# A change to a kernel

A Trainium2 kernel in Tile. Each change is traced through the code before it is run; then its result is given, and at the end why.

## The inputs

From the reference program:

~~~python
D_MODEL = 1024
BATCH = 1
SEQ = 1024
DEPTH = 2
SC_GROUPS = 8
SC_WIDTH = 512
SC_WIDTH_CONV = 3
CF_GROUPS = 8
CF_WIDTH = 512
CF_WIDTH_CONV = 31
EV_IN = 3 * SC_WIDTH + 2 * CF_WIDTH
EV_OUT_IN = SC_WIDTH + CF_WIDTH
LRU_HEADS = 8
LRU_WIDTH = 512
LRU_BLOCK = LRU_WIDTH // LRU_HEADS
LRU_CONV = 4
LRU_C = 8.0
DIL_PATTERNS = ((128, 1), (512, 4), (2048, 16))
N_DIL_GROUPS = len(DIL_PATTERNS)
DIL_HEADS = 4
DIL_HEAD_DIM = 64
DIL_OUT = DIL_HEADS * DIL_HEAD_DIM
DIL_QKV = N_DIL_GROUPS * DIL_OUT
ATTN_BLOCK = 128
OD_IN = 2 * LRU_WIDTH + 3 * DIL_QKV
OD_OUT_IN = LRU_WIDTH + DIL_OUT
D_FF = 2816
FFN_CONV = 3
N_EVEN = (DEPTH + 1) // 2
N_ODD = DEPTH // 2
EPS = 1e-6
kernel_name = "hybrid_conv_lru_dilated_trunk"
_drawn_inputs = setup_inputs
def setup_inputs(seed: int = 0) -> dict:
    key = jax.random.key(seed)
    ks = iter(jax.random.split(key, 40))
    f32 = jnp.float32
    def nrm(shape, fan_in):
        return jax.random.normal(next(ks), shape, f32) * (fan_in ** -0.5)
    def gain(shape):
        return 1.0 + 0.05 * jax.random.normal(next(ks), shape, f32)
    def bias(shape):
        return 0.01 * jax.random.normal(next(ks), shape, f32)
    u = jax.random.uniform(next(ks), (N_ODD, LRU_WIDTH), f32, minval=0.9, maxval=0.999)
    a0 = u ** (1.0 / LRU_C)
    lam = jnp.log(a0) - jnp.log1p(-a0)
    return {
        "x": jax.random.normal(next(ks), (BATCH, SEQ, D_MODEL), f32),
        "mix_norm_g": gain((DEPTH, D_MODEL)),
        "ffn_norm_g": gain((DEPTH, D_MODEL)),
        "ev_w_in": nrm((N_EVEN, D_MODEL, EV_IN), D_MODEL),
        "ev_sc_conv_w": nrm((N_EVEN, SC_WIDTH_CONV, SC_WIDTH), SC_WIDTH_CONV),
        "ev_cf_conv_w": nrm((N_EVEN, CF_WIDTH_CONV, CF_WIDTH), CF_WIDTH_CONV),
        "ev_cf_conv_b": bias((N_EVEN, CF_WIDTH)),
        "ev_cf_ln_g": gain((N_EVEN, CF_WIDTH)),
        "ev_cf_ln_b": bias((N_EVEN, CF_WIDTH)),
        "ev_w_out": nrm((N_EVEN, EV_OUT_IN, D_MODEL), EV_OUT_IN),
        "od_w_in": nrm((N_ODD, D_MODEL, OD_IN), D_MODEL),
        "od_lru_conv_w": nrm((N_ODD, LRU_CONV, LRU_WIDTH), LRU_CONV),
        "od_lru_conv_b": bias((N_ODD, LRU_WIDTH)),
        "od_lru_wa": nrm((N_ODD, LRU_HEADS, LRU_BLOCK, LRU_BLOCK), LRU_BLOCK),
        "od_lru_ba": bias((N_ODD, LRU_WIDTH)),
        "od_lru_wx": nrm((N_ODD, LRU_HEADS, LRU_BLOCK, LRU_BLOCK), LRU_BLOCK),
        "od_lru_bx": bias((N_ODD, LRU_WIDTH)),
        "od_lru_lam": lam,
        "od_q_norm_g": gain((N_ODD, DIL_HEAD_DIM)),
        "od_k_norm_g": gain((N_ODD, DIL_HEAD_DIM)),
        "od_w_out": nrm((N_ODD, OD_OUT_IN, D_MODEL), OD_OUT_IN),
        "ffn_w_gate": nrm((DEPTH, D_MODEL, D_FF), D_MODEL),
        "ffn_w_up": nrm((DEPTH, D_MODEL, D_FF), D_MODEL),
        "ffn_conv_w": nrm((DEPTH, FFN_CONV, D_FF), FFN_CONV),
        "ffn_conv_b": bias((DEPTH, D_FF)),
        "ffn_w_down": nrm((DEPTH, D_FF, D_MODEL), D_FF),
    }
def setup_inputs(seed=0):
    import zlib
    import numpy as np
    out = dict(_drawn_inputs(seed))
    spreads = {}
    factors = {'ev_cf_conv_b': 4.472,
     'ev_cf_ln_b': 8.0,
     'od_lru_conv_b': 2.811,
     'od_lru_ba': 64.0,
     'od_lru_bx': 55.104,
     'od_q_norm_g': 8.0,
     'od_k_norm_g': 8.0,
     'ffn_conv_b': 8.0}
    for name, (base, spread) in spreads.items():
        noise = np.random.default_rng([zlib.crc32(name.encode()), seed]).standard_normal(out[name].shape)
        drawn = base * np.exp(spread * noise) if base else spread * noise
        out[name] = __import__('jax').numpy.asarray(drawn.astype(out[name].dtype))
    for name, factor in factors.items():
        out[name] = (out[name] * factor).astype(out[name].dtype)
    return out
~~~

## The kernel

This version passes the check below. Parts that the changes do not touch are left out, as marked.

~~~python
import math
from contextlib import ExitStack
import numpy as np
import concourse.bass as bass
import concourse.tile as tile
from concourse import mybir
from concourse._compat import with_exitstack
F32 = mybir.dt.float32
F32R = mybir.dt.float32r
AF = mybir.ActivationFunctionType
ALU = mybir.AluOpType
AX = mybir.AxisListType
P = 128
D = 1024
S = 1024
NT = S // P
KD = D // P
EPS = 1e-6
NEG = -1.0e30
DFF = 2816
NF = DFF // P
DIL = ((128, 1), (512, 4), (2048, 16))
NH = 4
DH = 64
_C = {}
# ... lines 26 to 33 left out
NPAR = _n
U_EVIN, U_EVOUT = 0, 20
U_F = (28, 28 + 66 + 26 + 6)
U_LRU = 28 + 66
U_QKV = U_LRU + 8
U_ODOUT = U_QKV + 18
NU = U_F[1] + 66
@with_exitstack
def trunk(ctx, tc, x, wpk, par, wgate, masks, ident, out):
    nc = tc.nc
    cpool = ctx.enter_context(tc.tile_pool(name="cpool", bufs=1))
    hpool = ctx.enter_context(tc.tile_pool(name="hpool", bufs=8))
    xpool = ctx.enter_context(tc.tile_pool(name="xpool", bufs=2))
    npool = ctx.enter_context(tc.tile_pool(name="npool", bufs=1))
    dpool = ctx.enter_context(tc.tile_pool(name="dpool", bufs=1, space=bass.MemoryType.DRAM))
    uid = [0]
    def nm(s):
        uid[0] += 1
        return f"{s}_{uid[0]}"
    def h_tile():
        return hpool.tile([P, 4, 512], F32R, tag="hT", name=nm("hT"))
    def g_tile(dt=F32):
        return E["g"].tile([P, 1024], dt, tag="g", name=nm("g"))
    def x_tile(a, b):
        return xpool.tile([P, a, b], F32, tag="x", name=nm("x"))
    E = {}
    def e_tile(dt=F32):
        return E["e"].tile([P, 1024], dt, tag="e", name=nm("e"))
    def mm_tile():
        return E["mm"].tile([P, 1024], F32, tag="mm", name=nm("mm"))
    def tr_tile(shape):
        return E["tr"](shape)
    def open_w(st):
        E["w"] = st.enter_context(tc.tile_pool(name=nm("wp"), bufs=8, reuse_waits="tile"))
        E["r"] = st.enter_context(tc.tile_pool(name=nm("rp"), bufs=2, reuse_waits="tile"))
        E["g"] = st.enter_context(tc.tile_pool(name=nm("gp"), bufs=8, reuse_waits="tile"))
    def open_e(st):
        E["e"] = st.enter_context(tc.tile_pool(name=nm("ep"), bufs=7, reuse_waits="tile"))
        E["t"] = lambda: e_tile()[:, 0:512]
    def t_tile():
        return E["t"]()
    def open_ffn(st):
        for key, bufs in (("hx", 6), ("s", 6), ("r2", 2), ("tp", 5)):
            E[key] = st.enter_context(tc.tile_pool(name=nm(key + "p"), bufs=bufs, reuse_waits="tile"))
        E["t"] = lambda: E["tp"].tile([P, 512], F32, tag="tp", name=nm("tp"))
        E["u"] = st.enter_context(
            tc.tile_pool(name=nm("up"), bufs=6, space=bass.MemoryType.PSUM, reuse_waits="tile"))
        open_tr(st, 2)
    def hx_tile():
        return E["hx"].tile([P, 4, 512], F32R, tag="hx", name=nm("hx"))
    def u_tile():
        return E["u"].tile([P, 512], F32, tag="u", name=nm("u"))
    def open_psum(st, mm_bufs, tr_bufs):
        E["mm"] = st.enter_context(
            tc.tile_pool(name=nm("mmp"), bufs=mm_bufs, space=bass.MemoryType.PSUM, reuse_waits="tile"))
        open_tr(st, tr_bufs)
    def open_tr(st, tr_bufs):
        trp = st.enter_context(
            tc.tile_pool(name=nm("trp"), bufs=tr_bufs, space=bass.MemoryType.PSUM, reuse_waits="tile"))
        E["tr"] = lambda shape: trp.tile(shape, F32, tag="tr", name=nm("tr"))
    idt = cpool.tile([P, P], F32, name="idt")
    parm = cpool.tile([P, NPAR], F32, name="parm")
    msk = cpool.tile([P, 3, P], F32, name="msk")
    one1 = cpool.tile([P, P], F32, name="one1")
    nhalf = cpool.tile([P, 8], F32, name="nhalf")
    ecst = cpool.tile([P, 4], F32, name="ecst")
    stw, ste = ExitStack(), ExitStack()
    open_w(stw)
    open_e(ste)
    open_psum(ste, 3, 2)
    raws = {}
    def raw_tile():
        return E["r"].tile([P, 1024], F32, tag="raw", name=nm("raw"))
    def fetch(u):
        raw = raw_tile()
        nc.sync.dma_start(raw, wpk[u])
        return raw
    def w_tile():
        return E["w"].tile([P, 1024], F32R, tag="w", name=nm("w"))
    last_lo = [None]
    def split(raw, alloc, parts=(slice(0, 1024),)):
        hi, lo = alloc(), alloc()
        for p in parts:
            nc.scalar.copy(hi[:, p], raw[:, p])
            last_lo[0] = nc.vector.tensor_sub(lo[:, p], raw[:, p], hi[:, p].bitcast(F32))
        return hi, lo
    def load_w(u, alloc=w_tile):
        raw = raws.pop(u) if u in raws else fetch(u)
        return split(raw, alloc, cuts) if u == U_EVIN else split(raw, alloc)
    xs = [x_tile(KD, 512) for _ in range(2)]
    nc.scalar.dma_start(parm[:, 0:32], par[:, 0:32])
    raw0 = raws[U_EVIN] = raw_tile()
# ... lines 126 to 130 left out
    for i in range(1, 8):
        hf, c = i // 4, slice(2 * (i % 4), 2 * (i % 4) + 2)
        nc.sync.dma_start(xs[hf][:, c, :], x[hf, :, c, :])
        if i == 3:
            raws[U_EVIN + 1] = fetch(U_EVIN + 1)
    nc.sync.dma_start(idt, ident)
    nc.sync.dma_start(parm[:, 32:], par[:, 32:])
    nc.sync.dma_start(msk, masks)
# ... lines 139 to 141 left out
    def pc(name, i=0):
        c = _C[name] + i
        return parm[:, c:c + 1]
    xscr = [dpool.tile([2, P, KD, 512], F32, name=f"xscr{i}") for i in range(3)]
    fscr = [dpool.tile([NF, P, 1024], F32, name=f"fscr{i}") for i in range(2)]
    vscr = dpool.tile([2, S, 256], F32, name="vscr")
    ascr = dpool.tile([2, S, 264], F32, name="ascr")
    class Pair:
        def __init__(self):
            self.t = [[h_tile() for _ in range(2)] for _ in range(2)]
        def hi(self, k):
            return self.t[0][k // 4][:, k % 4, :]
        def lo(self, k):
            return self.t[1][k // 4][:, k % 4, :]
    def mm(o, l, r, st, sp):
        nc.tensor.matmul(o, lhsT=l, rhs=r, start=st, stop=sp)
    def colvec(sm, nt, scale):
        pv = tr_tile([P, nt])
        for T in range(nt):
            mm(pv[:, T:T + 1], sm[:, T * P:(T + 1) * P], one1[:, 0:1], True, True)
        rs = cpool.tile([P, nt], F32, tag=f"rs{nt}", bufs=4, name=nm("rs"))
        nc.vector.tensor_scalar(rs, pv, scale, EPS, ALU.mult, ALU.add)
        nc.gpsimd.tensor_tensor(rs, rs, nhalf[:, :nt], ALU.pow)
        return rs
    def diag(dg, rs, nt):
        for T in range(nt):
            nc.vector.tensor_scalar(dg[:, T * P:(T + 1) * P], idt, rs[:, T:T + 1], None, ALU.mult)
    class Norm:
        def __init__(self, n, xs):
            self.n, self.xs, self.acc, self.rs, self.dg, self.br = n, xs, {}, {}, {}, None
        def gain(self, c):
            return pc("ng", 8 * self.n + c)
        def stat(self, hf, c):
            xk = self.xs[hf][:, c, :]
            if hf not in self.acc:
                self.acc[hf] = npool.tile([P, 512], F32, tag="acc", name=nm("acc"))
                nc.scalar.activation(self.acc[hf], xk, AF.Square)
            else:
                sq = t_tile()
                nc.scalar.activation(sq, xk, AF.Square)
                nc.gpsimd.tensor_add(self.acc[hf], self.acc[hf], sq)
        def prep(self, hf):
            self.rs[hf] = rs = colvec(self.acc[hf], 4, 1.0 / D)
            self.dg[hf] = t_tile()
            diag(self.dg[hf], rs, 4)
        def spread(self, hf):
            ps = tr_tile([P, 512])
            mm(ps, one1, self.dg[hf][:, 0:512], True, True)
            if self.br is None:
                self.br = npool.tile([P, 1024], F32, tag="br", name=nm("br"))
            nc.scalar.copy(self.br[:, hf * 512:(hf + 1) * 512], ps)
        def part(self, hi, lo, src, scale=None):
            if scale is None:
                nc.scalar.copy(hi, src)
                nc.vector.tensor_sub(lo, src, hi.bitcast(F32))
            else:
                nc.scalar.activation(hi, src, AF.Identity, scale=scale)
                nc.vector.scalar_tensor_tensor(lo, src, scale, hi.bitcast(F32), ALU.mult, ALU.subtract)
    class Plain(Norm):
        def __init__(self, n, xs):
            super().__init__(n, xs)
            self.hT = [Pair(), None]
        def put(self, hf, c):
            if self.hT[hf] is None:
                self.hT[hf] = Pair()
            h = self.hT[hf]
            self.part(h.hi(c), h.lo(c), self.xs[hf][:, c, :], self.gain(c))
    class Fast(Norm):
        def __init__(self, n, xs):
            super().__init__(n, xs)
            self.op = {}
        def tiles(self, name):
            if name not in self.op:
                a = hx_tile if name in ("T1", "T2", "T3") else h_tile
                self.op[name] = (a(), a())
            return self.op[name]
        def split(self, name, k, src, scale=None):
            hi, lo = self.tiles(name)
            self.part(hi[:, k, :], lo[:, k, :], src, scale)
        def put(self, hf, c):
            k, low = c % 4, c < 4
            x0, x1 = self.xs[0], self.xs[hf]
            g = self.gain(c)
            if hf == 0:
                self.split("B11" if low else "B21", k, x0[:, c, :], g)
            elif low:
                t1 = x0[:, k, :]
                nc.vector.tensor_sub(t1, x1[:, k, :], t1)
                nc.scalar.activation(t1, t1, AF.Identity, scale=g)
                self.split("T1", k, t1)
            else:
                t = x0[:, k, :]
                b22 = t_tile()
                nc.scalar.activation(b22, x1[:, c, :], AF.Identity, scale=g)
                nc.vector.tensor_sub(t, b22, t)
                self.split("T2", k, t)
                t3 = x1[:, k, :]
                self.split("B22", k, b22)
                nc.vector.scalar_tensor_tensor(t3, t3, self.gain(k), b22, ALU.mult, ALU.subtract)
                self.split("T3", k, t3)
                t4 = x0[:, c, :]
                nc.vector.scalar_tensor_tensor(t4, t4, g, t, ALU.mult, ALU.subtract)
                self.split("T4", k, t4)
    def in_part(ps, w, hT, hf, hook):
        wh, wl = w
        h = hT[hf]
        o = ps[:, hf * 512:(hf + 1) * 512]
        for k in range(KD):
            hook(k)
            c = slice(k * P, (k + 1) * P)
            mm(o, wh[:, c], h.hi(k), k == 0, False)
            mm(o, wl[:, c], h.hi(k), False, False)
            mm(o, wh[:, c], h.lo(k), False, k == KD - 1)
    def in_full(ps, w, hT):
        wh, wl = w
        for k in range(KD):
            c = slice(k * P, (k + 1) * P)
            for hf in range(2):
                o = ps[:, hf * 512:(hf + 1) * 512]
                mm(o, wh[:, c], hT[hf].hi(k), k == 0, False)
                mm(o, wh[:, c], hT[hf].lo(k), False, False)
            for hf in range(2):
                o = ps[:, hf * 512:(hf + 1) * 512]
                mm(o, wl[:, c], hT[hf].hi(k), False, k == KD - 1)
    def in_first(units, norm, hooks):
        pss, ws = [], []
        for hf in range(2):
            for i, u in enumerate(units):
                if hf == 0:
                    ws.append(load_w(u))
                    pss.append(mm_tile())
                in_part(pss[i], ws[i], norm.hT, hf, lambda k: hooks.get((hf, i, k), lambda: None)())
        return pss
    def in_unit(u, hT):
        w = load_w(u)
        ps = mm_tile()
        in_full(ps, w, hT)
        return ps
    def out_pair(xs, hf, cp, parts):
        ps = mm_tile()
        n = len(parts)
        t = slice(hf * 512, (hf + 1) * 512)
        for i, ((ah, al), (wh, wl)) in enumerate(parts):
            for cc in range(2):
                c = slice((2 * cp + cc) * P, (2 * cp + cc + 1) * P)
                o = ps[:, cc * 512:(cc + 1) * 512]
                mm(o, wh[:, c], ah[:, t], i == 0, False)
                mm(o, wh[:, c], al[:, t], False, False)
                mm(o, wl[:, c], ah[:, t], False, i == n - 1)
        xv = xs[hf][:, 2 * cp:2 * cp + 2, :]
        nc.vector.tensor_add(xv, xv, ps.rearrange("p (a b) -> p a b", a=2))
    def conv_rest(t, src, ws, n):
        for j in range(1, n):
            nc.vector.scalar_tensor_tensor(t[:, j:], src[:, :S - j], ws(n - 1 - j), t[:, j:], ALU.mult, ALU.add)
    def rows4():
        t = [h_tile().rearrange("p (a b) c -> p a (b c)", b=2) for _ in range(2)]
        return [t[j // 2][:, j % 2, :] for j in range(4)]
    def r_tile():
        return g_tile(F32R)
    def spill(xs, n):
        def f(hf, c):
            nc.sync.dma_start(xscr[n][hf, :, c, :], xs[hf][:, c, :])
        return f
    class Weights:
        def __init__(self, u):
            raw = E["r2"].tile([P, 2, 1024], F32, tag="raw", name=nm("raw"))
            nc.sync.dma_start(raw, wpk[u:u + 2].rearrange("u p c -> p u c"))
            self.s = {"A11": raw[:, 0, 0:512], "A12": raw[:, 0, 512:1024],
                      "A21": raw[:, 1, 0:512], "A22": raw[:, 1, 512:1024]}
        SUMS = {"S1": ("A21", "A22", ALU.add), "S2": ("S1", "A11", ALU.subtract),
                "S4": ("A12", "S2", ALU.subtract), "S3": ("A21", "A11", ALU.subtract)}
        def get(self, name):
            if name not in self.s:
                a, b, op = self.SUMS[name]
                self.s[name] = t_tile()
                nc.vector.tensor_tensor(self.s[name], self.s[a], self.s[b], op)
            w = E["s"].tile([P, 2, 512], F32R, tag="s", name=nm("s"))
            nc.scalar.copy(w[:, 0, :], self.s[name])
            nc.vector.tensor_sub(w[:, 1, :], self.s[name], w[:, 0, :].bitcast(F32))
            return w
    def product(bank, w, b, first):
        bh, bl = b
        for k in range(4):
            c = slice(k * P, (k + 1) * P)
            for j, (l, r) in enumerate(((w[:, 0, c], bh), (w[:, 0, c], bl), (w[:, 1, c], bh))):
                nc.tensor.matmul(bank, lhsT=l, rhs=r[:, k, :], start=first and k + j == 0,
                                 stop=k == 3 and j == 2, skip_group_check=True)
    def gate_up(layer, f, norm):
        w, op, br = Weights(U_F[layer] + 2 * f), norm.op, norm.br
        X, Y, Z = u_tile(), u_tile(), u_tile()
        ws = x_tile(4, 1024)
        g, t, a = ws[:, 0, :], ws[:, 1, :], ws[:, 0, :]
        s1, s5, s6 = ws[:, 2, 0:512], ws[:, 2, 512:1024], ws[:, 3, 0:512]
        lo, hi = slice(0, 512), slice(512, 1024)
        product(X, w.get("A11"), op["B11"], True)
        nc.scalar.copy(s1, X)
        yield
        product(Y, w.get("A12"), op["B21"], True)
        nc.vector.tensor_add(g[:, lo], s1, Y)
        yield
        product(Z, w.get("S1"), op["T1"], True)
        nc.scalar.copy(s5, Z)
        yield
        product(X, w.get("S2"), op["T2"], False)
        nc.scalar.copy(s6, X)
        yield
        product(Z, w.get("S4"), op["B22"], False)
        nc.vector.tensor_add(g[:, hi], s6, Z)
        nc.vector.tensor_mul(g, g, norm.br)
        nc.scalar.activation(t, g, AF.Identity, bias=pc(f"fb{layer}", f), scale=pc(f"fw{layer}", 44 + f))
        conv_rest(t, g, lambda i: pc(f"fw{layer}", 22 * i + f), 3)
        nc.scalar.activation(t, t, AF.Silu)
        nc.vector.tensor_mul(t, t, norm.br)
        yield
        product(X, w.get("S3"), op["T3"], False)
        nc.vector.tensor_add(s5, s5, X)
        yield
        product(X, w.get("A22"), op["T4"], False)
        nc.vector.tensor_mul(a[:, lo], t[:, lo], X)
        nc.vector.tensor_mul(a[:, hi], t[:, hi], s5)
        nc.sync.dma_start(fscr[layer][f], a)
        yield
    PASSES = ([(0, c) for c in range(6)], [(0, 6), (0, 7)] + [(1, c) for c in range(4)],
              [(1, c) for c in range(4, 8)])
    def ffn(layer, norm, xin, make, between):
        gen = {f: gate_up(layer, f, norm) for f in range(NF)}
        order = [0, 0, 1, 1, 0, 1, 0, 0, 0, 1, 0, 1, 1]
        for f in range(2, NF):
            order += [f, f - 1] + [f] * 5
        order.append(NF - 1)
        for n, f in enumerate(order):
            next(gen[f])
            if n == 5:
                norm.prep(1)
            elif n == 6:
                norm.spread(1)
        xs, done = {}, None
        for pi, keys in enumerate(PASSES):
            halves = sorted({hf for hf, _ in keys})
            for hf in halves:
                if hf not in xs:
                    xs[hf] = x_tile(KD, 512)
                    for cp in range(4):
                        c = slice(2 * cp, 2 * cp + 2)
                        nc.sync.dma_start(xs[hf][:, c, :], xin[hf, :, c, :])
            banks = [u_tile() for _ in keys]
            nw, na = P * len(keys), 512 * len(halves)
            runs = []
            for hf, c in keys:
                if runs and runs[-1][1] == c:
                    runs[-1][1] = c + 1
                else:
                    runs.append([c, c + 1])
            for f in range(NF):
                if pi == 2 and f == 5:
                    between(done)
                raw = E["r2"].tile([P, 2048], F32, tag="raw", name=nm("raw"))
                o = 0
                for c0, c1 in runs:
                    n = (c1 - c0) * P
                    nc.sync.dma_start(raw[:, o:o + n], wpk[U_F[layer] + 44 + f, :, c0 * P:c1 * P])
                    o += n
                nc.sync.dma_start(raw[:, o:o + na], fscr[layer][f, :, halves[0] * 512:halves[0] * 512 + na])
                al = h_tile if pi == 0 and f < 2 else hx_tile
                wh, wl = [al().rearrange("p a b -> p (a b)")[:, 0:nw + na] for _ in range(2)]
                nc.scalar.copy(wh, raw[:, 0:nw + na])
                nc.vector.tensor_sub(wl, raw[:, 0:nw + na], wh.bitcast(F32))
                for j, (hf, c) in enumerate(keys):
                    cs = slice(j * P, (j + 1) * P)
                    t0 = nw + (hf - halves[0]) * 512
                    ts = slice(t0, t0 + 512)
                    mm(banks[j], wh[:, cs], wh[:, ts], f == 0, False)
                    mm(banks[j], wh[:, cs], wl[:, ts], False, False)
                    mm(banks[j], wl[:, cs], wh[:, ts], False, f == NF - 1)
            if done is None:
                done = make(xs)
            for j, (hf, c) in enumerate(keys):
                nc.vector.tensor_add(xs[hf][:, c, :], xs[hf][:, c, :], banks[j])
                done(hf, c)
        return done
    def mixer0(xs, norm, hooks):
        hT = norm.hT
        us, taps, ptaps = [], [], []
        NPT = 9
        def cf_evac(j, pa, pg):
            sg, t = e_tile(), g_tile()
            nc.vector.tensor_mul(sg, norm.br, pg)
            nc.scalar.activation(sg, sg, AF.Sigmoid)
            nc.gpsimd.tensor_mul(sg, sg, norm.br)
            nc.vector.tensor_mul(t, sg, pa)
            u = e_tile()
            nc.scalar.activation(u, t, AF.Identity, bias=pc("cfb", j), scale=pc("cfw", 4 * 30 + j))
            us.append(u)
            def dve(s):
                return lambda: nc.vector.scalar_tensor_tensor(
                    u[:, s:], t[:, :S - s], pc("cfw", 4 * (30 - s) + j), u[:, s:], ALU.mult, ALU.add)
            box = {}
            def pool(s):
                def f():
                    w = pc("cfw", 4 * (30 - s) + j)
                    if s == 1:
                        box["a"] = g_tile()
                        nc.gpsimd.memset(box["a"][:, 0:1], 0.0)
                        nc.scalar.activation(box["a"][:, 1:], t[:, :S - 1], AF.Identity, scale=w)
                    else:
                        tmp = e_tile()
                        nc.scalar.activation(tmp[:, s:], t[:, :S - s], AF.Identity, scale=w)
                        nc.gpsimd.tensor_add(box["a"][:, s:], box["a"][:, s:], tmp[:, s:])
                return f
            ptaps.extend(pool(s) for s in range(1, NPT + 1))
            taps.extend(dve(s) for s in range(NPT + 1, 31))
            taps.append(lambda: nc.vector.tensor_add(u, u, box["a"]))
        def run(n, m):
            for _ in range(min(m, len(ptaps))):
                ptaps.pop(0)()
            for _ in range(min(n, len(taps))):
                taps.pop(0)()
        cf = [U_EVIN + i for i in range(8)]
        pa0, pg0, pa1 = in_first(cf[:3], norm, hooks)
# ... lines 461 to 472 left out
        for j in range(4):
            u = U_EVIN + 8 + 3 * j
            pcv = in_unit(u, hT)
            c = e_tile()
            nc.vector.tensor_mul(c, norm.br, pcv)
            nc.gpsimd.tensor_mul(c, c, norm.br)
            run(6, 3)
            px = in_unit(u + 1, hT)
            nc.vector.tensor_mul(c, c, px)
            t = e_tile()
            nc.scalar.activation(t, c, AF.Identity, scale=pc("scw", 8 + j))
            conv_rest(t, c, lambda i: pc("scw", 4 * i + j), 3)
            nc.gpsimd.tensor_mul(t, t, norm.br)
# ... lines 486 to 492 left out
        def out_sc(i):
            out_pair(xs, i // 4, i % 4, parts)
        def colsum(on, sm):
            ps = mm_tile()
            for hf in range(2):
                s = slice(hf * 512, (hf + 1) * 512)
                mm(ps[:, s], on, sm[:, s], True, True)
            return ps
# ... lines 501 to 506 left out
        sq = e_tile()
# ... lines 508 to 516 left out
        for T in (1, 2, 3):
            out_sc(T)
        rs = colvec(sq, 8, 1.0 / 512.0)
        dg = e_tile()
        diag(dg, rs, 8)
        for T in (4, 5):
# ... lines 523 to 532 left out
        for T in (6, 7):
            out_sc(T)
        return [(ycf[k], load_w(U_EVOUT + 4 + k)) for k in range(4)]
    def lru(norm):
        hT = norm.hT
        lam = parm[:, _C["lam"]:_C["lam"] + 4]
        sp = cpool.tile([P, 4], F32, name="sp")
        ab = cpool.tile([P, 4], F32, name="ab")
        z = cpool.tile([P, 4], F32, name="zz")
        z2 = cpool.tile([P, 4], F32, name="z2")
# ... lines 543 to 560 left out
        def conv(j, px):
            xc = xca[:, j, :]
            xb = e_tile()
            nc.vector.tensor_mul(xb, norm.br, px)
            nc.scalar.activation(xc, xb, AF.Identity, bias=pc("lrb", j), scale=pc("lrw", 12 + j))
            conv_rest(xc, xb, lambda i: pc("lrw", 4 * i + j), 4)
            return xc, split(xc, lambda: e_tile(F32R))
# ... lines 568 to 585 left out
        def recip(r, ix, rc):
            for q in range(4):
                s = slice(q * 256, (q + 1) * 256)
                nc.vector.tensor_scalar(rc[:, s], r[:, s], 1.0, None, ALU.add)
                nc.vector.reciprocal(rc[:, s], rc[:, s])
        def scan(r, ix, rc):
            nc.scalar.activation(r, r, AF.Sqrt)
            nc.vector.scalar_tensor_tensor(r, r, 2.0, rc, ALU.mult, ALU.mult)
            nc.gpsimd.tensor_mul(ix, ix, r)
            nc.vector.tensor_scalar(rc, rc, 2.0, -1.0, ALU.mult, ALU.add)
            nc.vector.tensor_tensor_scan(r, rc, ix, 0.0, ALU.mult, ALU.add)
            return r
# ... lines 598 to 617 left out
    def attention(ys, norm1, st):
        hT = norm1.hT
        sp_ = st.enter_context(tc.tile_pool(name="attsb", bufs=2, reuse_waits="tile"))
        pS = st.enter_context(tc.tile_pool(name="pS", bufs=2, space=bass.MemoryType.PSUM, reuse_waits="tile"))
        pT_ = st.enter_context(tc.tile_pool(name="pT", bufs=2, space=bass.MemoryType.PSUM, reuse_waits="tile"))
        pM = st.enter_context(tc.tile_pool(name="pM", bufs=2, space=bass.MemoryType.PSUM, reuse_waits="tile"))
        def small(shape, tag, bufs=4, dt=F32):
            return sp_.tile(shape, dt, tag=tag, bufs=bufs, name=nm(tag))
        def pt_tile(shape):
            return pT_.tile(shape, F32, tag="pt", name=nm("pt"))
        def project(g, which, consume):
# ... lines 629 to 631 left out
            for tt in range(4):
                ps = pM.tile([P, 2, 256], F32, tag="pm", name=nm("pq"))
                for q in range(2):
                    T = 2 * tt + q
# ... lines 636 to 652 left out
        def undefer():
            while defer:
                defer.pop(0)()
        def rstd(T):
            return norm1.rs[T // 4][:, T % 4:T % 4 + 1]
        def scaled(tt, dv, ps):
            for q in range(2):
                nc.scalar.activation(dv[:, q, :], ps[:, q, :], AF.Identity, scale=rstd(2 * tt + q))
# ... lines 661 to 677 left out
                def turn():
                    qf = qn.rearrange("p a b -> p (a b)")
                    tp = pt_tile([P, 2, 2, P])
                    for pr in range(2):
                        for q in range(2):
                            nc.tensor.transpose(
                                tp[:, pr, q, :], qf[:, q * 256 + pr * P:q * 256 + (pr + 1) * P], idt)
                    for pr in range(2):
                        src = tp[:, pr].rearrange("p q t -> p (q t)").rearrange("p (i r) -> p r i", r=d)
                        n = 256 // d
                        dv = dst[pr].rearrange("p (r i) -> p r i", r=d)[:, :, tt * n:(tt + 1) * n]
                        nc.scalar.activation(dv, src, AF.Identity, scale=gcol)
# ... lines 690 to 693 left out
            def consume(tt, ps):
                if g == 0:
                    dv = dst[tt // 2].rearrange("p (b c) -> p b c", c=256)[:, 2 * (tt % 2):2 * (tt % 2) + 2, :]
                    scaled(tt, dv, ps)
                else:
                    vs = small([P, 2, 256], "k2", 3)
                    scaled(tt, vs, ps)
                    nc.sync.dma_start(
                        vscr[g - 1, tt * 256:(tt + 1) * 256, :].rearrange("(q p) c -> p q c", p=P), vs)
# ... lines 703 to 716 left out
        def qkv(g, box):
            box["v"] = [g_tile(), g_tile()]
            kq = x_tile(4, 1024)
            box["k"], box["q"] = [kq[:, 0, :], kq[:, 1, :]], [kq[:, 2, :], kq[:, 3, :]]
            yield from v_proj(g, box["v"])
            yield from qk_proj(g, 1, box["k"])
            yield from qk_proj(g, 0, box["q"])
        def blocks(g):
            d = DIL[g][1]
            L = S // d
            if g == 2:
                return [(m * P, 1) for m in range(8)]
            return [(r * L + b * P, 2 if b else 1) for r in range(d) for b in range(L // P)]
        def attend(g, box, bi, consume):
# ... lines 731 to 733 left out
            def scores():
                sc = t["sc"] = pS.tile([P, 2, 2, 256], F32, tag="S", name=nm("S"))
# ... lines 736 to 759 left out
            def turn():
                sm = t["sm"]
                pT = t["pT"] = small([P, 2, 4, P], "pT", 2)
                for kk in range(nk):
                    tp = pt_tile([P, 4, P])
                    for h in range(NH):
                        nc.tensor.transpose(tp[:, h, :], sm[:, h, kk * P:(kk + 1) * P], idt)
                    if kk == 0:
                        nc.scalar.copy(pT[:, kk], tp)
                    else:
                        nc.vector.tensor_copy(pT[:, kk], tp)
            def values():
                o = t["sc"][:, 0].rearrange("p a b -> p (a b)")[:, 0:256]
                pT, res = t["pT"], t["res"]
                for h in range(NH):
                    for kk in range(nk):
                        vb = bi - (nk - 1) + kk
                        c = (vb % 4) * 256 + h * DH
                        mm(o[:, h * DH:(h + 1) * DH], pT[:, kk, h, :], vs[vb // 4][:, c:c + DH],
                           kk == 0, kk == nk - 1)
                nc.scalar.copy(res[:, 0:256], o)
                return consume(bi, res)
            return scores, turn, values
        qgs = cpool.tile([P, 1], F32, name="qgs")
        nc.vector.tensor_scalar(qgs, pc("qg"), DH ** -0.5, None, ALU.mult)
        def spill_att(g):
            d = DIL[g][1]
            def f(bi, res):
                dst = ascr[g - 1]
                if g == 1:
                    r, b = bi // 2, bi % 2
                    nc.sync.dma_start(dst.rearrange("(b i r) c -> b r i c", i=P, r=d)[b, r], res)
                else:
                    for rr in range(2):
                        nc.sync.dma_start(dst.rearrange("(i r) c -> r i c", r=d)[2 * bi + rr],
                                          res[rr * 64:(rr + 1) * 64, :])
            return f
        def run(gen, n=1):
            for _ in range(n):
                if next(gen, 0) == 0:
                    return False
            return True
        def weave(att, gen):
            att[0][0]()
            for i in range(8):
# ... lines 805 to 822 left out
        xs = {}
        def reload(hf, after):
            xs[hf] = x_tile(KD, 512)
            nc.vector.tensor_copy(xs[hf][:, 0:KD:2, 0:1].rearrange("p a b -> p (a b)"), after)
            for cp in range(4):
                c = slice(2 * cp, 2 * cp + 2)
                nc.sync.dma_start(xs[hf][:, c, :], xscr[1][hf, :, c, :])
# ... lines 830 to 835 left out
        R = {}
        def fetch_R(T):
            R[T] = small([P, 2, 264], "R", 2)
            nc.sync.dma_start(R[T], ascr[:, T * P:(T + 1) * P, :].rearrange("g p c -> p g c"))
        at = {}
        def combine(bi, res):
            rg = R[bi]
            M = small([P, 4], "M")
# ... lines 844 to 856 left out
            for g in range(3):
                nc.gpsimd.tensor_mul(vw[g], vw[g], e[:, g, :].unsqueeze(2).broadcast_to([P, 4, DH]))
            nc.gpsimd.tensor_add(vw[0], vw[0], vw[1])
            nc.vector.tensor_add(vw[0], vw[0], vw[2])
            if bi % 2 == 0:
                at[bi // 2] = E["g"].tile([P, 4, 256], F32R, tag="g", name=nm("at"))
            aq = at[bi // 2]
            o = slice((bi % 2) * P, (bi % 2 + 1) * P)
            def turn():
                tp = pt_tile([P, 2, P])
                for c in range(2):
                    nc.tensor.transpose(tp[:, c, :], rg[:, 0, c * P:(c + 1) * P], idt)
                nc.scalar.copy(aq[:, 0:2, o], tp)
                nc.vector.tensor_sub(aq[:, 2:4, o], tp, aq[:, 0:2, o].bitcast(F32))
            return turn
        def out_lru(hf, c):
            ps = pM.tile([P, 512], F32, tag="pm", name=nm("pl"))
            t = slice(hf * 512, (hf + 1) * 512)
            cs = slice(c * P, (c + 1) * P)
            for i, ((ah, al), (wh, wl)) in enumerate(plru):
                mm(ps, wh[:, cs], ah[:, t], i == 0, False)
                mm(ps, wh[:, cs], al[:, t], False, False)
                mm(ps, wl[:, cs], ah[:, t], False, i == 3)
            nc.vector.tensor_add(xs[hf][:, c, :], xs[hf][:, c, :], ps)
        def out_att(q, cp):
            ps = pM.tile([P, 2, 256], F32, tag="pm", name=nm("pa"))
            for cc in range(2):
                cs = slice((2 * cp + cc) * P, (2 * cp + cc + 1) * P)
                for i, (wh, wl) in enumerate(patt):
                    mm(ps[:, cc, :], wh[:, cs], at[q][:, i, :], i == 0, False)
                    mm(ps[:, cc, :], wh[:, cs], at[q][:, 2 + i, :], False, False)
                    mm(ps[:, cc, :], wl[:, cs], at[q][:, i, :], False, i == 1)
            xv = xs[q // 2][:, 2 * cp:2 * cp + 2, (q % 2) * 256:(q % 2 + 1) * 256]
            nc.vector.tensor_add(xv, xv, ps)
        norm = Fast(3, xs)
        keep = spill(xs, 2)
        E["tr"] = pt_tile
        E["t"] = lambda: small([P, 512], "k2", 3)
        att = [attend(0, box[0], bi, combine) for bi in range(8)]
        nmx, tn = {}, {}
# ... lines 897 to 901 left out
        for n in range(10):
# ... lines 903 to 914 left out
            for fn, *a in f[1:]:
                fn(*a)
            if n in (7, 8):
                for c in range(4 * (n - 7), 4 * (n - 7) + 4):
                    keep(0, c)
                    norm.stat(0, c)
                    norm.put(0, c)
            if 1 <= n <= 8:
                tn[n - 1] = att[n - 1][2]()
            if 2 <= n <= 9:
                tn[n - 2]()
            if n == 9:
                norm.prep(0)
        for cp in range(4):
            out_att(3, cp)
            if cp == 0:
                norm.spread(0)
            for c in (2 * cp, 2 * cp + 1):
                keep(1, c)
                norm.stat(1, c)
        return norm
    norm = Plain(0, xs)
    for hf in range(2):
        for c in range(KD):
            norm.put(hf, c)
    for c in range(KD):
        norm.stat(0, c)
    def second():
        norm.spread(0)
        for c in range(KD):
            norm.stat(1, c)
    parts = mixer0(xs, norm, {(0, 2, 4): lambda: norm.prep(0), (1, 0, 0): second,
                              (1, 1, 4): lambda: norm.prep(1), (1, 2, 2): lambda: norm.spread(1)})
    norm2 = Fast(2, xs)
    keep = spill(xs, 0)
    for hf in range(2):
        for cp in range(4):
            out_pair(xs, hf, cp, parts)
            if (hf, cp) == (1, 0):
                norm2.prep(0)
            elif (hf, cp) == (1, 1):
                norm2.spread(0)
            for c in (2 * cp, 2 * cp + 1):
                keep(hf, c)
                norm2.stat(hf, c)
                if hf == 0:
                    norm2.put(hf, c)
    ste.close()
    stw.close()
    def ffn_phase(layer, norm, make, between):
        st = ExitStack()
        open_ffn(st)
        for c in range(KD):
            norm.put(1, c)
        ffn(layer, norm, xscr[2 * layer], make, between)
        st.close()
    box = {}
    def to_mixer1(xs):
        n, keep = Plain(1, xs), spill(xs, 1)
        box["n"] = n
        def f(hf, c):
            keep(hf, c)
            n.stat(hf, c)
            n.put(hf, c)
        return f
    def between0(done):
        box["n"].prep(0)
        box["n"].spread(0)
    ffn_phase(0, norm2, to_mixer1, between0)
    norm = box["n"]
    stw, ste = ExitStack(), ExitStack()
    open_w(stw)
    open_e(ste)
    open_psum(ste, 3, 2)
    ys = lru(norm)
    ste.close()
    st = ExitStack()
    norm = attention(ys, norm, st)
    st.close()
    stw.close()
    def to_out(xs):
        return lambda hf, c: nc.sync.dma_start(out[hf, :, c, :], xs[hf][:, c, :])
    ffn_phase(1, norm, to_out, lambda done: None)
def _stationary(w):
    k, n = w.shape
    return w.reshape(k // P, P, n // P, P).transpose(2, 1, 0, 3).reshape(n // P, P, k)
def _moving(w):
    return w.reshape(w.shape[0] // P, P, w.shape[1])
def _chan(v):
    v = v.reshape(-1, v.shape[-1] // P, P)
    return v.transpose(2, 0, 1).reshape(P, -1)
def _pack(a):
# ... lines 1007 to 1012 left out
    units += list(_moving(a["ev_w_out"][0]))
    def ffn(l):
        g, u = _stationary(a["ffn_w_gate"][l]), _stationary(a["ffn_w_up"][l])
        r = []
        for f in range(NF):
            r += [g[f], u[f]]
        return r + list(_moving(a["ffn_w_down"][l]))
    units += ffn(0)
    w = a["od_w_in"][0]
    units += list(_stationary(w[:, :1024]))
# ... lines 1023 to 1027 left out
    units += list(_moving(a["od_w_out"][0]))
    units += ffn(1)
    wpk = np.stack(units)
    par = np.concatenate(
        [_chan(a["mix_norm_g"]), _chan(a["ffn_norm_g"]), _chan(a["ev_sc_conv_w"][0]), _chan(a["ev_cf_conv_w"][0]), _chan(a["ev_cf_conv_b"]),
         _chan(a["ev_cf_ln_g"]), _chan(a["ev_cf_ln_b"]), _chan(a["od_lru_conv_w"][0]),
         _chan(a["od_lru_conv_b"]), _chan(a["od_lru_ba"]), _chan(a["od_lru_bx"]), _chan(a["od_lru_lam"]),
         np.tile(a["od_q_norm_g"][0], 2)[:, None], np.tile(a["od_k_norm_g"][0], 2)[:, None],
# ... lines 1036 to 1042 left out
    wg = wg.reshape(P, 1024)
    q = np.arange(P)[:, None]
    k = np.arange(P)[None, :]
    m = np.zeros((P, 3, P), np.float32)
    m[:, 0] = np.where(k >= q, 0.0, NEG)
    m[:, 1] = np.where(k <= q, 0.0, NEG)
    m[:, 2] = np.where((k <= q) & (k // 64 == q // 64), 0.0, NEG)
    x = a["x"][0].reshape(2, 512, KD, P).transpose(0, 3, 2, 1)
    return {"x": x, "wpk": wpk, "par": par, "wgate": wg, "masks": m,
            "ident": np.eye(P, dtype=np.float32)}
def kernel(**inputs):
# ... lines 1054 to 1058 left out
    for name, a in packed.items():
        a = np.ascontiguousarray(a)
        arrays[f"in_{name}_dram"] = a
        args.append(nc.dram_tensor(f"in_{name}_dram", a.shape, F32, kind="ExternalInput").ap())
    args.append(nc.dram_tensor("out_0_dram", (2, P, KD, 512), F32, kind="ExternalOutput").ap())
# ... lines 1064 to 1068 left out
~~~

## The check

Each version is built for the chip and then run in the instruction-level simulator with its race detector on. The run must end, and the outputs must be finite and agree with the reference within bounds. A version can fail by a data race, a semaphore race, a deadlock, NaN or inf, wrong values, a read of memory that it has not written, or a refusal by the build. The simulator fills memory that was never written with NaN and refuses most reads of bytes that still belong to an earlier tile. Tile gives a tile its slot at its first write; tiles of one tag take their slots in the order in which the code first writes them, while other ready work may be reordered; a deadlock over slots is found when the kernel is built.

## Change 1, to the kernel above

~~~diff
--- before.py
+++ after.py
@@ -73,14 +73,19 @@
     def t_tile():
         return E["t"]()
     def open_ffn(st):
-        for key, bufs in (("hx", 6), ("s", 6), ("r2", 2), ("tp", 5)):
-            E[key] = st.enter_context(tc.tile_pool(name=nm(key + "p"), bufs=bufs, reuse_waits="tile"))
+        for key, bufs, side in (("hx", 4, "left"), ("hy", 2, "right"), ("tp", 6, "right")):
+            E[key] = st.enter_context(tc.tile_pool(name=nm(key + "p"), bufs=bufs, side=side, reuse_waits="tile"))
         E["t"] = lambda: E["tp"].tile([P, 512], F32, tag="tp", name=nm("tp"))
         E["u"] = st.enter_context(
             tc.tile_pool(name=nm("up"), bufs=6, space=bass.MemoryType.PSUM, reuse_waits="tile"))
         open_tr(st, 2)
-    def hx_tile():
-        return E["hx"].tile([P, 4, 512], F32R, tag="hx", name=nm("hx"))
+    def open_gate(st):
+        for key, bufs in (("r2", 2), ("s", 6)):
+            E[key] = st.enter_context(tc.tile_pool(name=nm(key + "p"), bufs=bufs, side="left", reuse_waits="tile"))
+    def open_down(st):
+        E["rd"] = st.enter_context(tc.tile_pool(name=nm("rdp"), bufs=5, side="left", reuse_waits="tile"))
+    def hx_tile(key="hx"):
+        return E[key].tile([P, 4, 512], F32R, tag=key, name=nm(key))
     def u_tile():
         return E["u"].tile([P, 512], F32, tag="u", name=nm("u"))
     def open_psum(st, mm_bufs, tr_bufs):
@@ -165,7 +170,7 @@
         return rs
     def diag(dg, rs, nt):
         for T in range(nt):
-            nc.vector.tensor_scalar(dg[:, T * P:(T + 1) * P], idt, rs[:, T:T + 1], None, ALU.mult)
+            nc.scalar.activation(dg[:, T * P:(T + 1) * P], idt, AF.Identity, scale=rs[:, T:T + 1])
     class Norm:
         def __init__(self, n, xs):
             self.n, self.xs, self.acc, self.rs, self.dg, self.br = n, xs, {}, {}, {}, None
@@ -179,7 +184,7 @@
             else:
                 sq = t_tile()
                 nc.scalar.activation(sq, xk, AF.Square)
-                nc.gpsimd.tensor_add(self.acc[hf], self.acc[hf], sq)
+                nc.vector.tensor_add(self.acc[hf], self.acc[hf], sq)
         def prep(self, hf):
             self.rs[hf] = rs = colvec(self.acc[hf], 4, 1.0 / D)
             self.dg[hf] = t_tile()
@@ -212,35 +217,37 @@
             self.op = {}
         def tiles(self, name):
             if name not in self.op:
-                a = hx_tile if name in ("T1", "T2", "T3") else h_tile
+                a = {"T1": lambda: hx_tile("hy"), "T2": hx_tile, "T3": hx_tile}.get(name, h_tile)
                 self.op[name] = (a(), a())
             return self.op[name]
         def split(self, name, k, src, scale=None):
             hi, lo = self.tiles(name)
             self.part(hi[:, k, :], lo[:, k, :], src, scale)
-        def put(self, hf, c):
-            k, low = c % 4, c < 4
-            x0, x1 = self.xs[0], self.xs[hf]
-            g = self.gain(c)
-            if hf == 0:
-                self.split("B11" if low else "B21", k, x0[:, c, :], g)
-            elif low:
+        def put0(self, c):
+            self.split("B11" if c < 4 else "B21", c % 4, self.xs[0][:, c, :], self.gain(c))
+        def put1(self):
+            x0, x1 = self.xs[0], self.xs[1]
+            for k in range(4):
                 t1 = x0[:, k, :]
                 nc.vector.tensor_sub(t1, x1[:, k, :], t1)
-                nc.scalar.activation(t1, t1, AF.Identity, scale=g)
+                nc.scalar.activation(t1, t1, AF.Identity, scale=self.gain(k))
                 self.split("T1", k, t1)
-            else:
+            b22 = [t_tile() for _ in range(4)]
+            for k in range(4):
                 t = x0[:, k, :]
-                b22 = t_tile()
-                nc.scalar.activation(b22, x1[:, c, :], AF.Identity, scale=g)
-                nc.vector.tensor_sub(t, b22, t)
+                nc.scalar.activation(b22[k], x1[:, 4 + k, :], AF.Identity, scale=self.gain(4 + k))
+                nc.vector.tensor_sub(t, b22[k], t)
                 self.split("T2", k, t)
+            for k in range(4):
+                self.split("B22", k, b22[k])
+                self.stat(1, k)
+            for k in range(4):
                 t3 = x1[:, k, :]
-                self.split("B22", k, b22)
-                nc.vector.scalar_tensor_tensor(t3, t3, self.gain(k), b22, ALU.mult, ALU.subtract)
+                nc.vector.scalar_tensor_tensor(t3, t3, self.gain(k), b22[k], ALU.mult, ALU.subtract)
                 self.split("T3", k, t3)
-                t4 = x0[:, c, :]
-                nc.vector.scalar_tensor_tensor(t4, t4, g, t, ALU.mult, ALU.subtract)
+            for k in range(4):
+                t4 = x0[:, 4 + k, :]
+                nc.vector.scalar_tensor_tensor(t4, t4, self.gain(4 + k), x0[:, k, :], ALU.mult, ALU.subtract)
                 self.split("T4", k, t4)
     def in_part(ps, w, hT, hf, hook):
         wh, wl = w
@@ -306,15 +313,20 @@
         def __init__(self, u):
             raw = E["r2"].tile([P, 2, 1024], F32, tag="raw", name=nm("raw"))
             nc.sync.dma_start(raw, wpk[u:u + 2].rearrange("u p c -> p u c"))
+            self.made = {}
             self.s = {"A11": raw[:, 0, 0:512], "A12": raw[:, 0, 512:1024],
                       "A21": raw[:, 1, 0:512], "A22": raw[:, 1, 512:1024]}
         SUMS = {"S1": ("A21", "A22", ALU.add), "S2": ("S1", "A11", ALU.subtract),
                 "S4": ("A12", "S2", ALU.subtract), "S3": ("A21", "A11", ALU.subtract)}
+        def early(self, name):
+            self.made[name] = self.get(name)
         def get(self, name):
             if name not in self.s:
                 a, b, op = self.SUMS[name]
                 self.s[name] = t_tile()
                 nc.vector.tensor_tensor(self.s[name], self.s[a], self.s[b], op)
+            if name in self.made:
+                return self.made.pop(name)
             w = E["s"].tile([P, 2, 512], F32R, tag="s", name=nm("s"))
             nc.scalar.copy(w[:, 0, :], self.s[name])
             nc.vector.tensor_sub(w[:, 1, :], self.s[name], w[:, 0, :].bitcast(F32))
@@ -326,8 +338,8 @@
             for j, (l, r) in enumerate(((w[:, 0, c], bh), (w[:, 0, c], bl), (w[:, 1, c], bh))):
                 nc.tensor.matmul(bank, lhsT=l, rhs=r[:, k, :], start=first and k + j == 0,
                                  stop=k == 3 and j == 2, skip_group_check=True)
-    def gate_up(layer, f, norm):
-        w, op, br = Weights(U_F[layer] + 2 * f), norm.op, norm.br
+    def gate_up(layer, f, norm, w):
+        w, op = w or Weights(U_F[layer] + 2 * f), norm.op
         X, Y, Z = u_tile(), u_tile(), u_tile()
         ws = x_tile(4, 1024)
         g, t, a = ws[:, 0, :], ws[:, 1, :], ws[:, 0, :]
@@ -364,17 +376,34 @@
     PASSES = ([(0, c) for c in range(6)], [(0, 6), (0, 7)] + [(1, c) for c in range(4)],
               [(1, c) for c in range(4, 8)])
     def ffn(layer, norm, xin, make, between):
-        gen = {f: gate_up(layer, f, norm) for f in range(NF)}
+        st, st2 = ExitStack(), ExitStack()
+        open_ffn(st)
+        open_gate(st2)
+        w = [Weights(U_F[layer] + 2 * f) for f in range(2)]
+        for name in ("A11", "A12"):
+            for f in range(2):
+                w[f].early(name)
+        if 0 not in norm.rs:
+            norm.prep(0)
+        norm.put1()
+        gen = {f: gate_up(layer, f, norm, w[f] if f < 2 else None) for f in range(NF)}
         order = [0, 0, 1, 1, 0, 1, 0, 0, 0, 1, 0, 1, 1]
         for f in range(2, NF):
             order += [f, f - 1] + [f] * 5
         order.append(NF - 1)
         for n, f in enumerate(order):
             next(gen[f])
-            if n == 5:
+            if n == 0:
+                if norm.br is None:
+                    norm.spread(0)
+                for c in range(4, 8):
+                    norm.stat(1, c)
+            elif n == 4:
                 norm.prep(1)
             elif n == 6:
                 norm.spread(1)
+        st2.close()
+        open_down(st2)
         xs, done = {}, None
         for pi, keys in enumerate(PASSES):
             halves = sorted({hf for hf, _ in keys})
@@ -395,14 +424,14 @@
             for f in range(NF):
                 if pi == 2 and f == 5:
                     between(done)
-                raw = E["r2"].tile([P, 2048], F32, tag="raw", name=nm("raw"))
+                raw = E["rd"].tile([P, 2048], F32, tag="raw", name=nm("raw"))
                 o = 0
                 for c0, c1 in runs:
                     n = (c1 - c0) * P
                     nc.sync.dma_start(raw[:, o:o + n], wpk[U_F[layer] + 44 + f, :, c0 * P:c1 * P])
                     o += n
                 nc.sync.dma_start(raw[:, o:o + na], fscr[layer][f, :, halves[0] * 512:halves[0] * 512 + na])
-                al = h_tile if pi == 0 and f < 2 else hx_tile
+                al = h_tile if pi == 0 and f < 2 else (lambda: hx_tile("hy")) if f % 3 == 2 else hx_tile
                 wh, wl = [al().rearrange("p a b -> p (a b)")[:, 0:nw + na] for _ in range(2)]
                 nc.scalar.copy(wh, raw[:, 0:nw + na])
                 nc.vector.tensor_sub(wl, raw[:, 0:nw + na], wh.bitcast(F32))
@@ -418,7 +447,8 @@
             for j, (hf, c) in enumerate(keys):
                 nc.vector.tensor_add(xs[hf][:, c, :], xs[hf][:, c, :], banks[j])
                 done(hf, c)
-        return done
+        st2.close()
+        st.close()
     def mixer0(xs, norm, hooks):
         hT = norm.hT
         us, taps, ptaps = [], [], []
@@ -918,20 +948,15 @@
                 for c in range(4 * (n - 7), 4 * (n - 7) + 4):
                     keep(0, c)
                     norm.stat(0, c)
-                    norm.put(0, c)
+                    norm.put0(c)
             if 1 <= n <= 8:
                 tn[n - 1] = att[n - 1][2]()
             if 2 <= n <= 9:
                 tn[n - 2]()
-            if n == 9:
-                norm.prep(0)
         for cp in range(4):
             out_att(3, cp)
-            if cp == 0:
-                norm.spread(0)
             for c in (2 * cp, 2 * cp + 1):
                 keep(1, c)
-                norm.stat(1, c)
         return norm
     norm = Plain(0, xs)
     for hf in range(2):
@@ -950,24 +975,17 @@
     for hf in range(2):
         for cp in range(4):
             out_pair(xs, hf, cp, parts)
-            if (hf, cp) == (1, 0):
+            if (hf, cp) == (1, 1):
                 norm2.prep(0)
-            elif (hf, cp) == (1, 1):
+            elif (hf, cp) == (1, 2):
                 norm2.spread(0)
             for c in (2 * cp, 2 * cp + 1):
                 keep(hf, c)
-                norm2.stat(hf, c)
                 if hf == 0:
-                    norm2.put(hf, c)
+                    norm2.stat(0, c)
+                    norm2.put0(c)
     ste.close()
     stw.close()
-    def ffn_phase(layer, norm, make, between):
-        st = ExitStack()
-        open_ffn(st)
-        for c in range(KD):
-            norm.put(1, c)
-        ffn(layer, norm, xscr[2 * layer], make, between)
-        st.close()
     box = {}
     def to_mixer1(xs):
         n, keep = Plain(1, xs), spill(xs, 1)
@@ -980,7 +998,7 @@
     def between0(done):
         box["n"].prep(0)
         box["n"].spread(0)
-    ffn_phase(0, norm2, to_mixer1, between0)
+    ffn(0, norm2, xscr[0], to_mixer1, between0)
     norm = box["n"]
     stw, ste = ExitStack(), ExitStack()
     open_w(stw)
@@ -994,7 +1012,7 @@
     stw.close()
     def to_out(xs):
         return lambda hf, c: nc.sync.dma_start(out[hf, :, c, :], xs[hf][:, c, :])
-    ffn_phase(1, norm, to_out, lambda done: None)
+    ffn(1, norm, xscr[2], to_out, lambda done: None)
 def _stationary(w):
     k, n = w.shape
     return w.reshape(k // P, P, n // P, P).transpose(2, 1, 0, 3).reshape(n // P, P, k)
~~~

### Trace

1. Hunks in order.
 - `open_ffn`: pools "hx" 4 left, "hy" 2 right, "tp" 6 right. `open_gate`: "r2" 2 and "s" 6, left. `open_down`: "rd" 5, left. `hx_tile` takes a key.
 - `diag`: from VectorE to a ScalarE Identity with `scale=rs`. `stat`: the add moves from GpSimd to VectorE.
 - `Fast`: T1 goes to "hy"; `put` becomes `put0` and `put1`, with `stat(1, 0..3)` inside `put1`.
 - `Weights`: `early` and `made`.
 - `gate_up`: takes `w`; local `br` goes.
 - `ffn`: opens pools, makes weights early, runs `prep(0)`, `put1`, `spread(0)`, `stat(1, 4..7)`; `prep(1)` at n 4.
 - Down passes: raw from "rd", operands alternate hx/hy.
 - `attention` and the layer 0 tail: half 1 loses its stats, and some preps move. `ffn_phase` goes.

2. Does SBUF space hold? Growth over the old FFN phase is small, so it is added in bytes.
 - Gate phase: hx 4*8192 = 32768, hy 16384, tp 6*2048 = 12288, r2 2*8192 = 16384, s 6*4096 = 24576. Sum 102400.
 - Down phase: 32768 + 16384 + 12288 + rd 5*8192 = 40960. Sum 102400.
 - The first mixer, under the same outer pools, holds w 8, r 2, g 8 and e 7 tiles of 4096: 25*4096 = 102400.
 
 The three are equal, so the new phases need no more than a phase that already fits. PSUM stays 6 u + 2 tr = 8 banks, the number the Trainium skill's PSUM page gives per partition.

3. Do pools close in stack order? On the left hx lies below r2 and s. `st2.close()` drops s and r2, then `open_down(st2)` puts rd there. A closed `ExitStack` takes new entries. At the end `st2` closes before `st`; on the right tp goes before hy. The order is nested on both sides.

4. Are the new engine operands legal? `diag` reads `idt` and `rs[:, T:T + 1]`, both SBUF, and writes SBUF fp32. The ScalarE page allows scale as a per-partition pointer. `rs` is [P, nt] fp32, written by `nc.gpsimd.tensor_tensor(rs, rs, nhalf...)` before. The product is still identity times rstd. The VectorE add in `stat` has two full-partition SBUF inputs, both starting in quadrant 0. No operand moved to an engine that cannot read it.

5. Is the algebra in `put1` unchanged by the regrouped loops?
 - k = 0: `t1 = x0[:, 0]` becomes (x1 - x0), then times gain, split into T1.
 - Second loop: `b22[0]` is gain(4)*x1[:, 4]; x0[:, 0] becomes b22 - T1, split as T2.
 - Third: B22 from `b22[0]`, then `stat(1, 0)` reads x1[:, 0], still raw.
 - Fourth: x1[:, 0] is overwritten by gain*x1 - b22, split as T3.
 - Fifth: x0[:, 4] becomes gain*x0[:, 4] - x0[:, 0], and x0[:, 0] still holds T2.
 
 For k = 3 the indices are 3 and 7, the same chain. The overwrite of x1[:, 0:4] comes after the stats that need it. Chunks x1[:, 4:8] are never overwritten, so `stat(1, 4..7)` at n 0 reads raw values.

6. Are half 0's stats and spills still done before x0 changes? Layer 0: `keep(hf, c)` for both halves, `stat(0, c)` and `put0(c)` under `if hf == 0`. Layer 1: `keep(0, c)`, `stat(0, c)`, `put0(c)` at n 7 and 8, `keep(1, c)` in the `out_att` loop. All stand before `put1`, and Tile orders the write after those reads. Each chunk of half 1 is counted once: 0..3 in `put1`, 4..7 at n 0.

7. Can the tp tag deadlock with six slots? Layer 1 is the tighter case.
 - `prep(0)` writes dg[0], held until `spread(0)` at n 0: slot 1.
 - Four b22 tiles: slots 2 to 5, held until T3.
 - `stat(1, 0)` writes acc directly. `stat(1, 1)` takes an sq: slot 6. Its reader is the VectorE add directly after it; then the slot frees for k = 2 and 3.
 
 The peak is 6 of 6. The sixth slot's release needs only the add, which needs acc[1]. That one-buffer tag needs acc[0] read by `colvec` in `prep(0)`, which is earlier. No wait points to later code. Layer 0 has dg[0] in the e pool, so five.

8. Do later tp users fit? n 4: S1 of generator 0 and dg[1]. n 5: S1 of generator 1. n 6: S2 of generator 0, then `spread(1)` frees dg[1]. That is four. n 7: S4 while S2 lives. Steady state interleaves two generators with at most two sums each. The slots suffice.

9. Does the x tag (2 slots) jam? x0 and x1 fill it. At n 0 the first `ws` is written by `nc.scalar.copy(s1, X)`; x0's last access is the T4 loop, earlier. The `stat(1, 4..7)` after it read x1, not x0. The second `ws` is first written at n 2, after those reads released x1. `order` begins 0, 0, 1, 1. No jam.

10. Is br complete before use? First reader is `nc.vector.tensor_mul(g, g, norm.br)` in the fifth step of generator 0, n 7. `spread(0)` is before or at n 0, `spread(1)` at n 6. dg[1] comes from `prep(1)` at n 4, after all eight stats. The body names `norm.br`, read when run, so dropping local `br` leaves no unbound name or None.

11. Weights: `early` makes A11 of 0 and 1, then A12 of both: four s slots. `get` pops them at n 0 to 3. S1 tiles take slots five and six at n 4 and 5; S2 at n 6 reuses A11 of generator 0, consumed at n 0. Raw: two r2 slots for f 0 and 1. Generator 2 starts at n 13, when generator 0 has had its seven steps (n 0, 1, 4, 6, 7, 8, 10). The slot is free on code order.

12. Operand tags: hy holds T1's pair, hx the T2 and T3 pairs, h the B11, B21, B22 and T4 pairs: 2, 4 and 8 exactly. In the down passes f = 2 uses hy, f = 3 and 4 hx, f = 5 hy; each wh/wl pair's last readers are its own matmuls. Pass 0 f = 0, 1 take four h tiles. The largest width is 768 + 1024 = 1792 in a 2048 tile.

13. Does the move of `prep(0)` break names? In layer 1 `0 not in norm.rs` holds and `E["tr"]`, `E["t"]` are the FFN ones set in `open_ffn`. In layer 0 rs and br exist. Only `Plain` keeps `put`, and `to_mixer1` and the first norm are Plain. Lines in `attention` (weave, combine) are partly left out; the printed Fast callers are all renamed. `between0` uses tp and tr before `st.close()`.

14. Weighing: no fault was found. The riskiest new access is x1 and x0 being recycled as `ws` around the late stats; `order = [0, 0, 1, 1, ...]`, with the stats at n 0, closes it. What stays open is the builder's handling of `side` and the exactly full tp tag in layer 1. The forecast is a pass.

Verdict before the run: it passes the check (chance of passing: 84 in 100).

### Result

The version passed the check. It also gave the right result on a Trainium2 chip.

## Why change 1 passed

A near version read memory that it had not written, or went out of bounds:

~~~text
RuntimeError: Attempt to read data for sbuf tensor br_255_2198 (id: 216) accessed memory that's potentially conflicting with
  - br_41_292 (line 196, id: 41)
~~~

From that version to this one:

~~~diff
--- before.py
+++ after.py
@@ -241,4 +241,5 @@
             for k in range(4):
                 self.split("B22", k, b22[k])
+                self.stat(1, k)
             for k in range(4):
                 t3 = x1[:, k, :]
@@ -383,9 +384,9 @@
             for f in range(2):
                 w[f].early(name)
+        if 0 not in norm.rs:
+            norm.prep(0)
         norm.put1()
         gen = {f: gate_up(layer, f, norm, w[f] if f < 2 else None) for f in range(NF)}
         order = [0, 0, 1, 1, 0, 1, 0, 0, 0, 1, 0, 1, 1]
-        if 0 not in norm.rs:
-            norm.prep(0)
         for f in range(2, NF):
             order += [f, f - 1] + [f] * 5
@@ -396,9 +397,9 @@
                 if norm.br is None:
                     norm.spread(0)
-                for c in range(8):
+                for c in range(4, 8):
                     norm.stat(1, c)
-            elif n == 5:
+            elif n == 4:
                 norm.prep(1)
-            elif n == 7:
+            elif n == 6:
                 norm.spread(1)
         st2.close()
~~~

The place that broke in the near version is the second half of `br`. `npool` has `bufs=1`, so each norm's `br` reuses the bytes of the previous one. `spread(hf)` fills only `self.br[:, hf * 512:(hf + 1) * 512]`, yet `nc.vector.tensor_mul(g, g, norm.br)` reads all 1024 columns.

With `order = [0, 0, 1, 1, 0, 1, 0, 0, ...]`, generator 0 advances at n 0, 1, 4, 6 and 7. That read is in its fifth step, at n 7. The body runs `next(gen[f])` before the `if` chain, so a spread at n 7 is traced after the read.

The near version had `elif n == 7: norm.spread(1)`. Columns 512 to 1023 of `br_255_2198` then still belonged to `br_41_292`, and the message names that pair. Here `elif n == 6` writes them one trip earlier, and `prep(1)` moves to n 4 ahead of it. The rule against reading bytes that belong to an earlier tile comes from the checker's description and the message.

The near version's `for c in range(8)` at n 0 would also have summed x1[:, 0:4] after `put1` had overwritten it with T3. That second fault was not run to an output; this version sums only 4 to 7 there.

The trace in hindsight. Step 10 decided it: the first `norm.br` reader is at n 7 and `spread(1)` at n 6, one trip before. Step 5 rightly placed `stat(1, k)` before the T3 overwrite. Step 14 ranked the `ws` reuse of x0 and x1 as the riskiest access; the near run shows that `br` was the place that broke. The build and run settle its two open doubts: `side` was accepted, and the tp tag with six of six slots did not deadlock. Step 13 rested partly on left-out lines of `attention` for the callers.

To carry over. When a norm's steps are moved among generator trips, list the trip of the first full-width read of a one-buffer tile such as `br`, and check that every partial write comes in an earlier trip, counting that `next` runs before the hook of the same trip.
